# Hybrid transformer layer: two gated FFNs around pooling, forget-gate and memory attention

A Trainium2 kernel in Tile, and a series of changes to it. Each change is traced through the code, then its result is given.

The kernel runs 256 token rows as two tiles of 128 partitions through a gated FFN, a mixer with three gated branches and a second gated FFN. Every fp32 operand of the large products is split into a high and a low F32R part, and `pair_group` saves products by a seven-product scheme on the k pairs whose form pages exist, while `mm_group` uses plain products. The large weights stream through `wp`, long-lived pages share 30 slots of `pg`, short tiles share eight slots of `tp`, and all sums and transposes share the eight banks of `mp`. Small steps such as transposes, norms and attention stages wait in the deque `side` and are issued one at a time by `tick()` between matrix products. Data order between engines follows from the tracked accesses to each tile, so program order at build time decides which value a read sees.

## The inputs

The reference program's inputs, by name, type and shape:

~~~text
x: float32 [1, 256, 2048]
mem: float32 [1, 256, 2048]
ffn1_norm: float32 [1, 2048]
ffn1_w_gate_up: float32 [1, 2048, 11264]
ffn1_w_down: float32 [1, 5632, 2048]
mix_norm: float32 [1, 2048]
mem_norm: float32 [1, 2048]
w_in: float32 [1, 2048, 10256]
b_forget: float32 [1, 16]
pool_w: float32 [1, 4, 128, 128]
pool_scale: float32 [1, 512]
w_pool_up: float32 [1, 512, 2048]
fox_q_norm: float32 [1, 64]
fox_k_norm: float32 [1, 64]
w_fox_o: float32 [1, 1024, 2048]
w_mem_kv: float32 [1, 2048, 1024]
mem_q_norm: float32 [1, 128]
mem_k_norm: float32 [1, 128]
w_mem_o: float32 [1, 512, 2048]
w_out: float32 [1, 2048, 2048]
ffn2_norm: float32 [1, 2048]
ffn2_w_gate_up: float32 [1, 2048, 11264]
ffn2_w_down: float32 [1, 5632, 2048]
~~~

## The kernel

This version passes the check below.

~~~python
from collections import deque
from contextlib import ExitStack
import concourse.bass as bass
import concourse.tile as tile
from concourse import mybir
from concourse._compat import with_exitstack
from concourse.masks import make_identity
F32 = mybir.dt.float32
F32R = mybir.dt.float32r
I32 = mybir.dt.int32
AF = mybir.ActivationFunctionType
ALU = mybir.AluOpType
AX = mybir.AxisListType
P = 128
T = 2
S = 256
D = 2048
KD = D // P
FF = 5632
NFC = FF // 512
DOWN = (2, 5, 8, 11, 14)
MIXED = (3, 0, 4, 1, 5, 2, 6, 7)
KF = FF // P
EPS = 1e-6
WINDOWS = (2, 4, 8, 16)
MASKED = -1e30
MAGIC = float(0x5F3759DF)
@with_exitstack
def hybrid_layer(
    ctx: ExitStack,
    tc: tile.TileContext,
    x,
    mem,
    ffn1_norm,
    ffn1_w_gate_up,
    ffn1_w_down,
    mix_norm,
    mem_norm,
    w_in,
    b_forget,
    pool_w,
    pool_scale,
    w_pool_up,
    fox_q_norm,
    fox_k_norm,
    w_fox_o,
    w_mem_kv,
    mem_q_norm,
    mem_k_norm,
    w_mem_o,
    w_out,
    ffn2_norm,
    ffn2_w_gate_up,
    ffn2_w_down,
    out,
):
    nc = tc.nc
    PSUM = bass.MemoryType.PSUM
    cp = ctx.enter_context(tc.tile_pool(name="cp", bufs=1))
    pp = ctx.enter_context(tc.tile_pool(name="pg", bufs=30))
    wp = ctx.enter_context(tc.tile_pool(name="wp", bufs=3))
    tp = ctx.enter_context(tc.tile_pool(name="tp", bufs=8))
    st = ctx.enter_context(tc.tile_pool(name="st", bufs=2))
    mp = ctx.enter_context(tc.tile_pool(name="mp", bufs=8, space=PSUM))
    dp = ctx.enter_context(tc.tile_pool(name="dp", bufs=1, space=bass.MemoryType.DRAM))
    side = deque()
    pause = [lambda: None]
    def tick():
        if side:
            side.popleft()()
    def drain():
        while side:
            tick()
    def page(shape, dtype, name):
        return pp.tile([P, *shape], dtype, tag="p", name=name)
    def pages(n, shape, dtype, name):
        return [page(shape, dtype, name) for _ in range(n)]
    def bank(name):
        return mp.tile([P, 512], F32, tag="m", name=name)
    def temp(shape, name, dtype=F32):
        return tp.tile([P, *shape], dtype, tag="t", name=name)
    def aux(shape, name):
        return mp.tile([P, *shape], F32, tag="m", name=name)
    xv = x[0].rearrange("(t p) d -> p t d", p=P)
    xc = pages(4, [T, 512], F32, "xc")
    def load_x(c0, n):
        tc.keep_in_program_order(
            nc.sync.dma_start(out=xc[c0 // 512][:, :, c0 % 512 : c0 % 512 + n], in_=xv[:, :, c0 : c0 + n])
        )
    load_x(0, 256)
    rows0 = cp.tile([16, P], F32, name="rows0")
    nc.scalar.dma_start(out=rows0, in_=ffn1_norm[0].rearrange("(k p) -> k p", p=P))
    warm = temp([512], "warm")
    nc.gpsimd.memset(warm, 0.0)
    act = st.tile([P, 1], F32, tag="act", name="act", bufs=1)
    nc.scalar.activation(act, warm[:, :1], AF.Silu)
    pwarm = aux([512], "pwarm")
    for _ in range(2):
        nc.tensor.matmul(pwarm, warm[:, :P], warm, start=True, stop=True)
    ident = cp.tile([P, P], F32, name="ident")
    make_identity(nc, ident)
    cols0 = cp.tile([P, 16], F32, name="cols0")
    pcols0 = aux([16], "pcols0")
    nc.tensor.transpose(pcols0, rows0, ident[:16, :16])
    nc.vector.tensor_copy(cols0, pcols0)
    tri = cp.tile([P, S], F32, name="tri")
    nc.gpsimd.memset(tri, 1.0)
    nc.gpsimd.affine_select(
        out=tri, in_=tri, pattern=[[1, S]], compare_op=ALU.is_ge, fill=0.0, base=0, channel_multiplier=-1
    )
    mask = cp.tile([P, P], F32, name="mask")
    nc.gpsimd.memset(mask, 0.0)
    nc.gpsimd.affine_select(
        out=mask, in_=mask, pattern=[[-1, P]], compare_op=ALU.is_ge, fill=MASKED, base=0, channel_multiplier=1
    )
    inv = cp.tile([P, 16], F32, name="inv")
    nc.gpsimd.iota(
        inv, pattern=[[1, 16]], base=1, channel_multiplier=0, allow_small_or_imprecise_dtypes=True
    )
    cols = cp.tile([P, 56], F32, name="cols")
    bforget = cp.tile([P, 16], F32, name="bforget")
    rows = cp.tile([56, P], F32, name="rows")
    def small_loads():
        nc.vector.reciprocal(inv, inv)
        for i, g in enumerate((mix_norm, mem_norm, ffn2_norm)):
            nc.scalar.dma_start(out=rows[16 * i : 16 * i + 16, :], in_=g[0].rearrange("(k p) -> k p", p=P))
        nc.scalar.dma_start(out=rows[48:52, :], in_=pool_scale[0].rearrange("(k p) -> k p", p=P))
        for i, g in enumerate((fox_q_norm, fox_k_norm)):
            for r in range(2):
                nc.scalar.dma_start(out=rows[52 + i : 53 + i, 64 * r : 64 * r + 64], in_=g)
        for i, g in enumerate((mem_q_norm, mem_k_norm)):
            nc.scalar.dma_start(out=rows[54 + i : 55 + i, :], in_=g)
        nc.scalar.dma_start(out=bforget, in_=b_forget[0].partition_broadcast(P))
    def small_cols():
        pcols = aux([56], "pcols")
        nc.tensor.transpose(pcols, rows, ident[:56, :56])
        nc.vector.tensor_copy(cols, pcols)
    G_FFN1 = cols0
    G_MIX, G_MEM, G_FFN2 = (cols[:, 16 * i : 16 * i + 16] for i in range(3))
    G_POOL = cols[:, 48:52]
    G_FQ, G_FK, G_MQ, G_MK = (cols[:, 52 + i : 53 + i] for i in range(4))
    def rsqrt(ss, n, scale, name):
        v = st.tile([P, n], F32, tag=f"v{n}", name=name + "v")
        nc.vector.tensor_scalar(v, ss, scale, EPS, ALU.mult, ALU.add)
        y = st.tile([P, n], F32, tag=f"y{n}", name=name + "y", bufs=3)
        a = st.tile([P, n], F32, tag=f"a{n}", name=name + "a")
        ai = a.bitcast(I32)
        nc.vector.tensor_scalar(ai, v.bitcast(I32), 1, None, ALU.logical_shift_right)
        nc.vector.tensor_scalar(y.bitcast(I32), ai, -1.0, MAGIC, ALU.mult, ALU.add)
        for _ in range(3):
            nc.vector.tensor_tensor(a, y, y, ALU.mult)
            nc.vector.scalar_tensor_tensor(a, a, -0.5, v, ALU.mult, ALU.mult)
            nc.vector.scalar_tensor_tensor(y, a, 1.5, y, ALU.add, ALU.mult)
        return y
    def split(dst, j0, nj, src, gain=None):
        h, lo = dst[:, j0 : j0 + nj, 0, :], dst[:, j0 : j0 + nj, 1, :]
        if gain is None:
            nc.scalar.activation(h, src, AF.Copy)
            nc.vector.tensor_tensor(lo, src, h.bitcast(F32), ALU.subtract)
        else:
            nc.scalar.activation(h, src, AF.Copy, scale=gain)
            nc.vector.scalar_tensor_tensor(lo, src, gain, h.bitcast(F32), ALU.mult, ALU.subtract)
    def to_lhs_part(tiles, jj, src, gains, name):
        dst = page([2, 2, S], F32R, name)
        tiles.append(dst)
        ps = aux([2, S], name)
        for j in range(2):
            for t in range(T):
                k = 2 * jj + j
                nc.tensor.transpose(ps[:, j, t * P : (t + 1) * P], src(t)[:, k * P : (k + 1) * P], ident)
        if gains is None or isinstance(gains, float):
            split(dst, 0, 2, ps, gains)
        else:
            for j in range(2):
                k = 2 * jj + j
                split(dst, j, 1, ps[:, j : j + 1, :], gains[:, k : k + 1])
    def to_lhs(tiles, src, gains, name):
        return [lambda jj=jj: to_lhs_part(tiles, jj, src, gains, name) for jj in range(2)]
    def lhs_of(tiles):
        return lambda k, part, t: tiles[k // 2][:, k % 2, part, t * P : (t + 1) * P]
    def form_page(forms, tiles, j):
        xp = tiles[j]
        v, f = temp([2, S], "fv"), temp([4, P], "ff")
        nc.vector.tensor_tensor(v, xp[:, :, 0, :].bitcast(F32), xp[:, :, 1, :].bitcast(F32), ALU.add)
        a12, a22, a11, a21 = (v[:, kk, t * P : (t + 1) * P] for kk in range(2) for t in range(T))
        nc.vector.tensor_tensor(f[:, 0, :], a21, a22, ALU.subtract)
        nc.vector.tensor_tensor(f[:, 1, :], f[:, 0, :], a11, ALU.subtract)
        nc.vector.tensor_tensor(f[:, 2, :], a11, a21, ALU.subtract)
        nc.vector.tensor_tensor(f[:, 3, :], f[:, 1, :], a12, ALU.add)
        dst = page([2, 4, P], F32R, "form")
        nc.scalar.activation(dst[:, 0, :, :], f, AF.Copy)
        nc.vector.tensor_tensor(dst[:, 1, :, :], f, dst[:, 0, :, :].bitcast(F32), ALU.subtract)
        forms[j] = dst
    def parts(n):
        return (
            wp.tile([P, n], F32R, tag="wh", name="wh", bufs=5),
            wp.tile([P, n], F32R, tag="wl", name="wl", bufs=5),
        )
    def cut(dst, src):
        nc.scalar.activation(dst[0], src, AF.Copy)
        nc.vector.tensor_tensor(dst[1], src, dst[0].bitcast(F32), ALU.subtract)
    def add_product(ps, sides, wt, col, start, stop):
        for q, (part, i) in enumerate(((0, 0), (1, 0), (0, 1))):
            nc.tensor.matmul(
                ps, sides[part], wt[i][:, col : col + 512], start=start and q == 0, stop=stop and q == 2
            )
    def pair_group(w, c0, c1, lhs, forms, order, seven=None, hook=None, early=False, pieces=0):
        seven = list(forms) if seven is None else seven
        at = [i for i, u in enumerate(order) if u in seven]
        acc, terms = {}, {}
        def into(key, last):
            if key not in acc:
                acc[key] = bank("mm")
                return acc[key], True, last
            return acc[key], False, last
        for i, u in enumerate(order):
            end = i == len(order) - 1
            if hook:
                hook(i, u)
            raw = wp.tile([P, 2, 2, 512], F32, tag="raw", name="raw")
            step = 1 if i < pieces else 2
            for k in range(0, 2, step):
                for n, cc in enumerate((c0, c1)):
                    one = nc.sync.dma_start(
                        out=raw[:, n, k : k + step, :],
                        in_=w[(2 * u + k) * P : (2 * u + k + step) * P, cc : cc + 512].rearrange(
                            "(k p) c -> p k c", p=P
                        ),
                    )
                    if pieces:
                        tc.keep_in_program_order(one)
            if i < pieces:
                for kk in range(2):
                    for n in range(2):
                        wt = parts(512)
                        cut(wt, raw[:, n, kk, :])
                        for t in range(T):
                            ps, start, stop = into((t, n), False)
                            add_product(ps, [lhs(2 * u + kk, q, t) for q in range(2)], wt, 0, start, stop)
                    tick()
                continue
            if u not in seven:
                for n in range(2):
                    wt = parts(1024)
                    cut(wt, raw[:, n, :, :].rearrange("p k c -> p (k c)"))
                    for t in range(T):
                        for kk in range(2):
                            ps, start, stop = into((t, n), end and kk == 1)
                            add_product(ps, [lhs(2 * u + kk, q, t) for q in range(2)], wt, kk * 512, start, stop)
                    if not at or i > at[-1] or 1 < i < at[0] or (early and i == 0):
                        tick()
                continue
            last = i == at[-1]
            s = raw.rearrange("p n k c -> p (n k) c")
            plain = parts(1024)
            cut(plain, s[:, 0:2, :].rearrange("p s c -> p (s c)"))
            ta, tb = page([2, 512], F32, "ta"), page([2, 512], F32, "tb")
            nc.vector.tensor_tensor(ta, s[:, 3:4, :].to_broadcast([P, 2, 512]), s[:, 1:3, :], ALU.add)
            ha = (page([1024], F32R, "hah"), page([1024], F32R, "hal"))
            cut(ha, ta.rearrange("p s c -> p (s c)"))
            plain2 = parts(512)
            cut(plain2, s[:, 2, :])
            nc.vector.tensor_tensor(tb[:, 0, :], ta[:, 0, :], s[:, 2, :], ALU.add)
            nc.vector.tensor_tensor(tb[:, 1, :], tb[:, 0, :], s[:, 0, :], ALU.add)
            hb = (page([1024], F32R, "hbh"), page([1024], F32R, "hbl"))
            cut(hb, tb.rearrange("p s c -> p (s c)"))
            fm = lambda m: [forms[u][:, q, m, :] for q in range(2)]
            xq = lambda kk, t: [lhs(2 * u + kk, q, t) for q in range(2)]
            for key, sides, wt, col in (
                ("p1", xq(1, 0), plain, 512),
                ((0, 0), xq(0, 0), plain, 0),
                ("p5", fm(0), ha, 0),
                ("p7", fm(2), ha, 512),
                ((0, 1), fm(3), plain2, 0),
                ("p6", fm(1), hb, 0),
                ((1, 0), xq(0, 1), hb, 512),
            ):
                ps, start, stop = into(key, last if isinstance(key, str) else end)
                add_product(ps, sides, wt, col, start, stop)
            if last:
                a, u3, u4, v = (temp([512], n) for n in ("ua", "u3", "u4", "uv"))
                nc.scalar.activation(a, acc["p1"], AF.Copy)
                nc.vector.tensor_tensor(u3, acc["p6"], a, ALU.add)
                nc.vector.tensor_tensor(u4, acc["p5"], u3, ALU.subtract)
                nc.vector.tensor_tensor(u3, acc["p7"], u3, ALU.add)
                nc.vector.tensor_tensor(v, acc["p5"], u3, ALU.subtract)
                terms = {(0, 0): a, (1, 0): u3, (0, 1): u4, (1, 1): v}
        return acc, terms
    def mm_group(w, c0, kt, lhs, cols=((0, 512),), before=None):
        ncol = sum(n for _, n in cols)
        per, half = 2048 // ncol, 1024 // ncol
        ps = [[bank("mm") for _ in cols] for _ in range(T)]
        cuts = [0, 1, 2, 3, 4, 6, *range(8, kt + 1, per)] if before else [*range(0, kt, per), kt]
        for k0, k1 in zip(cuts, cuts[1:]):
            nk = k1 - k0
            if k0 % per == 0:
                whole = wp.tile([P, per, ncol], F32, tag="raw", name="raw")
            raw = whole[:, k0 % per : k0 % per + nk, :]
            load = nc.sync.dma_start(
                out=raw,
                in_=w[k0 * P : (k0 + nk) * P, c0 : c0 + ncol].rearrange("(k p) c -> p k c", p=P),
            )
            if before:
                tc.keep_in_program_order(load)
            if before:
                before(k0)
            for h0 in range(0, nk, half):
                nh = min(half, nk - h0)
                wh, wl = (b.rearrange("p (k c) -> p k c", c=ncol) for b in parts(half * ncol))
                rv, hv, lv = raw[:, h0 : h0 + nh, :], wh[:, :nh, :], wl[:, :nh, :]
                nc.scalar.activation(hv, rv, AF.Copy)
                nc.vector.tensor_tensor(lv, rv, hv.bitcast(F32), ALU.subtract)
                for t in range(T):
                    for kk in range(nh):
                        k = k0 + h0 + kk
                        for i, (o, n) in enumerate(cols):
                            for q, (part, wt) in enumerate(((0, wh), (0, wl), (1, wh))):
                                nc.tensor.matmul(
                                    ps[t][i][:, :n],
                                    lhs(k, part, t),
                                    wt[:, kk, o : o + n],
                                    start=k == 0 and q == 0,
                                    stop=k == kt - 1 and q == 2,
                                )
                tick()
        return ps
    def sumsq(ss, t, c, src):
        junk = temp([512], "junk")
        return nc.scalar.activation(junk, src, AF.Square, accum_out=ss[:, t, c : c + 1])
    def row_rstd(ss, name):
        r = st.tile([P, T], F32, tag="rr", name=name + "r")
        nc.vector.tensor_reduce(r, ss, axis=AX.X, op=ALU.add)
        return rsqrt(r, T, 1.0 / D, name)
    def sums(acc, terms, n):
        return [[acc[t, n]] + ([terms[t, n]] if terms else []) for t in range(T)]
    class Stream:
        def __init__(self, views):
            self.views, self.cur = views, {}
        def load(self, c):
            self.cur[c] = page([T, 512], F32, "xr")
            nc.sync.dma_start(out=self.cur[c], in_=self.views[c])
        def added(self, c, ps):
            xr = self.cur.pop(c)
            for t in range(T):
                for one in ps[t]:
                    nc.vector.tensor_tensor(xr[:, t, :], one, xr[:, t, :], ALU.add)
            return xr
    def residual(old, gains, name):
        ss = st.tile([P, T, 4], F32, tag="ss", name=name + "ss")
        kept = dp.tile([4, P, T * 512], F32, name=name + "d")
        tiles, rs = [], []
        def cb(c, ps):
            xr = old.added(c, ps)
            side.extend(to_lhs(tiles, lambda t: xr[:, t, :], gains[:, 4 * c : 4 * c + 4], name))
            for t in range(T):
                sumsq(ss, t, c, xr[:, t, :])
            nc.sync.dma_start(out=kept[c], in_=xr.rearrange("p t n -> p (t n)"))
            if c == 3:
                rs.append(row_rstd(ss, name))
        return cb, tiles, rs, Stream([kept[c].rearrange("p (t n) -> p t n", t=T) for c in range(4)])
    def form_steps(forms, tiles, n=3):
        return [lambda j=j: form_page(forms, tiles, j) for j in range(n)]
    def ffn(lx, forms, rs, wgu, wd, stream, cb, before=None):
        hid, flat = [], {}
        hdram = dp.tile([NFC - 1, P, 4 * S], F32, tag="hd", name="hd", bufs=2)
        rh = st.tile([P, T], F32, tag="rh", name="rh")
        def put(c, hd):
            dst = []
            def turn(jj):
                if jj == 0:
                    dst.append(page([4, S], F32, "hf"))
                ps = aux([2, S], "hid")
                for j in range(2):
                    for t in range(T):
                        k = 2 * jj + j
                        nc.tensor.transpose(ps[:, j, t * P : (t + 1) * P], hd[t][:, k * P : (k + 1) * P], ident)
                nc.scalar.activation(dst[0][:, 2 * jj : 2 * jj + 2, :], ps, AF.Copy)
                if jj == 1:
                    nc.sync.dma_start(out=hdram[c], in_=dst[0].rearrange("p k s -> p (k s)"))
            return [lambda: turn(0), lambda: turn(1)]
        def get(c):
            if c < NFC - 1:
                flat[c] = page([4, S], F32, "hg")
                nc.sync.dma_start(out=flat[c].rearrange("p k s -> p (k s)"), in_=hdram[c])
        def use(c):
            if c < NFC - 1:
                f = flat.pop(c)
                for jj in range(2):
                    hid.append(page([2, 2, S], F32R, "hid"))
                    split(hid[-1], 0, 2, f[:, 2 * jj : 2 * jj + 2, :])
        def gated(c, gate, up):
            hd = []
            for t in range(T):
                s = gate[t]
                if c == 0:
                    s = temp([512], "sg")
                nc.scalar.activation(s, gate[t], AF.Silu, scale=rs[0][:, t : t + 1])
                h = temp([512], "hd") if c == 0 else up[t]
                nc.vector.scalar_tensor_tensor(h, up[t], rh[:, t : t + 1], s, ALU.mult, ALU.mult)
                hd.append(h)
            return hd
        if before:
            ps, _ = pair_group(wgu, 0, FF, lx, {}, range(8), hook=before, pieces=2)
            nc.vector.tensor_scalar(rh, rs[0], 0.5, None, ALU.mult)
            up = [ps[t, 1] for t in range(T)]
            hd = gated(0, [ps[t, 0] for t in range(T)], up)
        else:
            pa = mm_group(wgu, 0, KD, lx)
            nc.vector.tensor_scalar(rh, rs[0], 0.5, None, ALU.mult)
            pb = mm_group(wgu, FF, KD, lx)
            hd = gated(0, [pa[t][0] for t in range(T)], [pb[t][0] for t in range(T)])
        side.extend(put(0, hd))
        for c in range(1, NFC):
            if c == NFC - 1:
                side.extend(put_last)
            acc, terms = pair_group(wgu, c * 512, FF + c * 512, lx, forms, MIXED)
            for n in range(2):
                for t in range(T):
                    d = terms[t, n]
                    nc.vector.tensor_tensor(d, acc[t, n], d, ALU.add)
            hd = gated(c, [terms[t, 0] for t in range(T)], [terms[t, 1] for t in range(T)])
            if c < NFC - 1:
                side.extend(put(c, hd))
            if c == NFC - 2:
                put_last = [lambda: get(0), lambda: get(1)]
        drain()
        use(0)
        last = to_lhs(hid, lambda t: hd[t], None, "hid")
        down = {}
        def first_block(i, u):
            if u % 2 == 0:
                c = u // 2
                if c + 2 < NFC - 1:
                    get(c + 2)
                if c + 1 < NFC - 1:
                    use(c + 1)
                elif c + 1 == NFC - 1:
                    for f in last:
                        f()
            if u + 1 in DOWN:
                form_page(down, hid, u + 1)
            if i == 17:
                stream.load(0)
                stream.load(1)
        def second_block(i, u):
            if i == 17:
                stream.load(2)
                stream.load(3)
        lh = lhs_of(hid)
        ps, terms = pair_group(wd, 0, 512, lh, down, range(KF // 2), DOWN, first_block)
        side.extend(pause * 6)
        for n in range(2):
            cb(n, sums(ps, terms, n))
        rest = [u for u in range(15) if u not in DOWN]
        order = [*range(15, 22), rest[0], *(u for both in zip(DOWN, rest[1:6]) for u in both), *rest[6:]]
        ps, terms = pair_group(wd, 1024, 1536, lh, down, order, DOWN, second_block)
        side.extend(pause * 2)
        for n in range(2):
            cb(2 + n, sums(ps, terms, n))
    ss0 = st.tile([P, T, 4], F32, tag="ss", name="ss0")
    tiles0, rs0 = [], []
    def prepare(c, jj):
        to_lhs_part(tiles0, jj, lambda t: xc[c][:, t, :], G_FFN1[:, 4 * c : 4 * c + 4], "x0")
    def before(i, u):
        if i == 0:
            prepare(0, 0)
        if i == 1:
            load_x(256, 256)
            prepare(0, 1)
            load_x(512, 512)
        if i == 2:
            prepare(1, 0)
        if i == 3:
            load_x(1024, 512)
            prepare(1, 1)
        if i == 4:
            prepare(2, 0)
        if i == 5:
            load_x(1536, 512)
            prepare(2, 1)
        if i > 5:
            prepare(3, i - 6)
    def row_sums(cs):
        for c in cs:
            for t in range(T):
                tc.keep_in_program_order(sumsq(ss0, t, c, xc[c][:, t, :]))
    side.extend(pause * 13)
    side.append(lambda: row_sums(range(4)) or rs0.append(row_rstd(ss0, "x0")))
    forms0 = {}
    side.appendleft(small_loads)
    side.extend(form_steps(forms0, tiles0))
    side.extend(pause * 3 + [small_cols])
    s0 = Stream([xv[:, :, c * 512 : (c + 1) * 512] for c in range(4)])
    cb, x1, rs, s1 = residual(s0, G_MIX, "x1")
    lx = lhs_of(x1)
    ffn(lhs_of(tiles0), forms0, rs0, ffn1_w_gate_up[0], ffn1_w_down[0], s0, cb, before=before)
    def head_norm(buf, nh, name):
        width = buf[0].shape[1]
        hd = width // nh
        hs = st.tile([P, T, nh], F32, tag=f"hs{nh}", name=name + "hs")
        for t in range(T):
            for c in range(width // 512):
                cs = slice(c * 512, (c + 1) * 512)
                n = 512 // hd
                sq = temp([n, hd], "sq")
                nc.scalar.activation(sq, buf[t][:, cs].rearrange("p (h d) -> p h d", d=hd), AF.Square)
                nc.vector.tensor_reduce(hs[:, t, c * n : (c + 1) * n], sq, axis=AX.X, op=ALU.add)
        r = rsqrt(hs.rearrange("p t h -> p (t h)"), T * nh, 1.0 / hd, name)
        for t in range(T):
            b3 = buf[t].rearrange("p (h d) -> p h d", d=hd)
            rb = r[:, t * nh : (t + 1) * nh].unsqueeze(2).to_broadcast([P, nh, hd])
            nc.vector.tensor_tensor(b3, b3, rb, ALU.mult)
    def head_T(dst, buf, gain, scale, name):
        def step(jj):
            ps = aux([2, S], name)
            for j in range(2):
                for t in range(T):
                    k = 2 * jj + j
                    nc.tensor.transpose(ps[:, j, t * P : (t + 1) * P], buf[t][:, k * P : (k + 1) * P], ident)
            o = 2 * (jj % 2)
            nc.vector.tensor_scalar(dst[jj // 2][:, o : o + 2, :], ps, gain, scale, ALU.mult, ALU.mult)
        return [lambda jj=jj: step(jj) for jj in range(2 * len(dst))]
    def project(w, c0, ncol, lhs, r, name, forms=None):
        if ncol == 512:
            both = page([T, ncol], F32, name)
            buf = [both[:, t, :] for t in range(T)]
        else:
            buf = pages(T, [ncol], F32, name)
        if forms:
            acc, terms = pair_group(w, c0, c0 + 512, lhs, forms, MIXED)
            for g in range(2):
                for t in range(T):
                    d = terms[t, g]
                    nc.vector.tensor_tensor(d, acc[t, g], d, ALU.add)
                    nc.scalar.activation(
                        buf[t][:, g * 512 : (g + 1) * 512], d, AF.Copy, scale=r[0][:, t : t + 1]
                    )
            return buf
        for g in range(ncol // 512):
            ps = mm_group(w, c0 + g * 512, KD, lhs)
            for t in range(T):
                nc.scalar.activation(
                    buf[t][:, g * 512 : (g + 1) * 512], ps[t][0], AF.Copy, scale=r[0][:, t : t + 1]
                )
        return buf
    win = w_in[0]
    mraw, mt, rm = [], [], []
    ssm = st.tile([P, T, 4], F32, tag="ss", name="ssm")
    def load_mem():
        for t in range(T):
            mraw.append(pages(2, [2, 512], F32, "mraw"))
            for i in range(2):
                nc.sync.dma_start(
                    out=mraw[t][i],
                    in_=mem[0, t * P : (t + 1) * P, i * 1024 : (i + 1) * 1024].rearrange("p (c n) -> p c n", n=512),
                )
    forms1 = {}
    side.extend(form_steps(forms1, x1))
    side.append(load_mem)
    side.extend(pause)
    for c in range(4):
        side.extend(to_lhs(mt, lambda t, c=c: mraw[t][c // 2][:, c % 2, :], G_MEM[:, 4 * c : 4 * c + 4], "memT"))
        side.append(lambda c=c: [sumsq(ssm, t, c, mraw[t][c // 2][:, c % 2, :]) for t in range(T)])
    side.append(lambda: rm.append(row_rstd(ssm, "rm")))
    qf = project(win, 512, 1024, lx, rs, "qf")
    head_norm(qf, 16, "qf")
    qT = pages(2, [4, S], F32, "qT")
    side.extend(head_T(qT, qf, G_FQ, 0.125, "qT"))
    kf = project(win, 1536, 1024, lx, rs, "kf", forms1)
    drain()
    head_norm(kf, 16, "kf")
    kT = pages(2, [4, S], F32, "kT")
    side.extend(pause * 2 + head_T(kT, kf, G_FK, 1.0, "kT"))
    lm = lhs_of(mt)
    km = project(w_mem_kv[0], 0, 512, lm, rm, "km")
    head_norm(km, 4, "km")
    mkT = page([4, S], F32, "mkT")
    side.extend(pause * 4 + head_T([mkT], km, G_MK, 1.0, "mkT"))
    ps = mm_group(win, 3584, KD, lx, cols=((0, 264), (264, 264)))
    z = st.tile([P, T, 16], F32, tag="z", name="z", bufs=1)
    qm2 = page([T, 512], F32, "qm")
    qm = [qm2[:, t, :] for t in range(T)]
    for t in range(T):
        r = rs[0][:, t : t + 1]
        nc.vector.scalar_tensor_tensor(z[:, t, :], ps[t][0][:, :16], r, bforget, ALU.mult, ALU.add)
        nc.scalar.activation(qm[t][:, :248], ps[t][0][:, 16:264], AF.Copy, scale=r)
        nc.scalar.activation(qm[t][:, 248:], ps[t][1][:, :264], AF.Copy, scale=r)
    e = st.tile([P, T, 16], F32, tag="e", name="e", bufs=1)
    nc.vector.scalar_tensor_tensor(e, z, -1.0, z, ALU.mult, ALU.max)
    nc.scalar.activation(e, e, AF.Exp, scale=-1.0)
    u = st.tile([P, T, 16], F32, tag="u", name="u", bufs=1)
    lf = st.tile([P, T, 16], F32, tag="lf", name="lf", bufs=1)
    nc.vector.tensor_scalar(u, e, 1.0, None, ALU.add)
    nc.scalar.activation(lf, u, AF.Ln)
    nc.vector.scalar_tensor_tensor(e, u, -1.0, e, ALU.add, ALU.subtract)
    nc.vector.reciprocal(u, u)
    nc.vector.tensor_tensor(e, e, u, ALU.mult)
    nc.vector.tensor_tensor(e, lf, e, ALU.subtract)
    nc.vector.scalar_tensor_tensor(lf, z, 0.0, e, ALU.min, ALU.subtract)
    head_norm(qm, 4, "qm")
    cd = dp.tile([16, S], F32, name="cd")
    cq = st.tile([P, T, 16], F32, tag="cq", name="cq", bufs=1)
    cb2 = []
    def cumulate():
        pc = aux([S], "pc")
        nc.tensor.matmul(pc[:16, :P], lf[:, 0, :], tri[:, :P], start=True, stop=True)
        nc.tensor.matmul(pc[:16, P:], lf[:, 0, :], tri[:, P:], start=True, stop=False)
        nc.tensor.matmul(pc[:16, P:], lf[:, 1, :], tri[:, :P], start=False, stop=True)
        ncT = st.tile([16, S], F32, tag="ncT", name="ncT", bufs=1)
        nc.vector.tensor_scalar(ncT, pc[:16, :], -1.0, None, ALU.mult)
        nc.sync.dma_start(out=cd, in_=ncT)
        pq = aux([T, 16], "pq")
        nc.tensor.matmul(pq[:, 0, :], tri[:, :P], lf[:, 0, :], start=True, stop=True)
        nc.tensor.matmul(pq[:, 1, :], tri[:, P:], lf[:, 0, :], start=True, stop=False)
        nc.tensor.matmul(pq[:, 1, :], tri[:, :P], lf[:, 1, :], start=False, stop=True)
        nc.vector.tensor_copy(cq, pq)
    def spread():
        for i in range(4):
            cb2.append(page([4, S], F32, "cb"))
            nc.sync.dma_start(out=cb2[i], in_=cd[4 * i : 4 * i + 4, :].partition_broadcast(P))
    mqT = page([4, S], F32, "mqT")
    side.extend(pause * 2 + [cumulate])
    side.extend(head_T([mqT], qm, G_MQ, 1.0, "mqT"))
    side.append(spread)
    vm = project(w_mem_kv[0], 512, 512, lm, rm, "vm")
    drain()
    def staged(n, steps, gap):
        first, *rest = steps
        side.append(lambda: first(0))
        side.extend(pause)
        for i in range(n):
            if i + 1 < n:
                side.append(lambda i=i: first(i + 1))
            for f in rest:
                side.append(lambda f=f, i=i: f(i))
            side.extend(pause * gap)
    ym = pages(2, [2, 2, S], F32R, "ym")
    msc = 128.0**-0.5
    mpr, mpt = {}, {}
    def mem_logits(h):
        lg = aux([T, S], "mlg")
        for t in range(T):
            nc.tensor.matmul(lg[:, t, :], mqT[:, h, t * P : (t + 1) * P], mkT[:, h, :], start=True, stop=True)
        nm = st.tile([P, T], F32, tag="nm", name="nm")
        nc.vector.tensor_reduce(nm, lg, axis=AX.X, op=ALU.max, negate=True)
        nc.vector.tensor_scalar(nm, nm, msc, None, ALU.mult)
        rsum = st.tile([P, T], F32, tag="rsum", name="rsum")
        pr = mpr[h] = temp([T, S], "mpr")
        for t in range(T):
            nc.scalar.activation(
                pr[:, t, :], lg[:, t, :], AF.Exp, bias=nm[:, t : t + 1], scale=msc, accum_out=rsum[:, t : t + 1]
            )
        nc.vector.reciprocal(rsum, rsum)
        for t in range(T):
            nc.vector.tensor_scalar(pr[:, t, :], pr[:, t, :], rsum[:, t : t + 1], None, ALU.mult)
    def mem_turn(h):
        pr = mpr.pop(h)
        pt = aux([T, S], "mpt")
        for m in range(2):
            for t in range(T):
                nc.tensor.transpose(pt[:, m, t * P : (t + 1) * P], pr[:, t, m * P : (m + 1) * P], ident)
        mpt[h] = temp([T, S], "mptc")
        nc.scalar.copy(mpt[h], pt)
    def mem_values(h):
        ptc = mpt.pop(h)
        av = aux([S], "mav")
        for m in range(2):
            nc.tensor.matmul(av, vm[m][:, h * P : (h + 1) * P], ptc[:, m, :], start=m == 0, stop=m == 1)
        split(ym[h // 2], h % 2, 1, av.unsqueeze(1))
    side.extend(pause)
    staged(4, (mem_logits, mem_turn, mem_values), 0)
    ps = mm_group(win, 0, KD, lx)
    yp = pages(2, [2, 2, S], F32R, "yp")
    poolw = temp([4, P], "poolw")
    nc.sync.dma_start(out=poolw, in_=pool_w[0].rearrange("g c d -> c g d"))
    uf = []
    for t in range(T):
        u = temp([512], "uf")
        nc.scalar.activation(u, ps[t][0], AF.Copy, scale=rs[0][:, t : t + 1])
        uf.append(u)
    pooled = {}
    def pool_window(g):
        w = WINDOWS[g]
        pu = aux([S], "pu")
        for t in range(T):
            nc.tensor.transpose(pu[:, t * P : (t + 1) * P], uf[t][:, g * P : (g + 1) * P], ident)
        ua, sa, sb = (temp([16 + S], "pool") for _ in range(3))
        for b in (ua, sa, sb):
            nc.gpsimd.memset(b[:, :16], 0.0)
        nc.scalar.copy(ua[:, 16:], pu)
        cur, nxt, step = ua, sa, 1
        while step < w:
            nc.vector.tensor_tensor(nxt[:, 16:], cur[:, 16:], cur[:, 16 - step : 16 + S - step], ALU.add)
            cur, nxt = nxt, (sb if nxt is sa else sa)
            step *= 2
        nc.vector.scalar_tensor_tensor(
            nxt[:, 16 + w :], cur[:, 16 + w :], 1.0 / w, ua[:, 16 + w :], ALU.mult, ALU.subtract
        )
        nc.vector.tensor_tensor(nxt[:, 16 : 16 + w], cur[:, 16 : 16 + w], inv[:, :w], ALU.mult)
        nc.vector.tensor_tensor(nxt[:, 16 : 16 + w], nxt[:, 16 : 16 + w], ua[:, 16 : 16 + w], ALU.subtract)
        pooled[g] = nxt
    def pool_mix(g):
        pm = aux([S], "pm")
        nc.tensor.matmul(pm, poolw[:, g, :], pooled.pop(g)[:, 16:], start=True, stop=True)
        split(yp[g // 2], g % 2, 1, pm.unsqueeze(1), G_POOL[:, g : g + 1])
    side.append(lambda: pool_window(0))
    for g in range(4):
        if g < 3:
            side.append(lambda g=g: pool_window(g + 1))
        else:
            side.extend(pause)
        side.append(lambda g=g: pool_mix(g))
    vf = project(win, 2560, 1024, lx, rs, "vf")
    drain()
    yf = pages(4, [2, 2, S], F32R, "yf")
    fpr, fpt = {}, {}
    def fox_logits(pair):
        fpr[pair] = []
        lgs = [aux([3 * P], "flg") for _ in range(2)]
        halves = [(lg, slice(64 * i, 64 * i + 64)) for i, lg in enumerate(lgs)]
        for lg, hs in halves:
            nc.tensor.matmul(lg[:, :P], qT[pair // 4][hs, pair % 4, :P], kT[pair // 4][hs, pair % 4, :P], start=True, stop=True)
        for lg, hs in halves:
            nc.tensor.matmul(lg[:, P:], qT[pair // 4][hs, pair % 4, P:], kT[pair // 4][hs, pair % 4, :], start=True, stop=True)
        for i, lg in enumerate(lgs):
            h = 2 * pair + i
            ck = cb2[h // 4][:, h % 4, :]
            pr = temp([3 * P], "fpr")
            nc.vector.scalar_tensor_tensor(pr[:, :P], lg[:, :P], cq[:, 0, h : h + 1], ck[:, :P], ALU.add, ALU.add)
            nc.vector.scalar_tensor_tensor(pr[:, P:], lg[:, P:], cq[:, 1, h : h + 1], ck, ALU.add, ALU.add)
            diag = pr.rearrange("p (b k) -> p b k", k=P)[:, 0:3:2, :]
            nc.vector.tensor_tensor(diag, diag, mask.unsqueeze(1).to_broadcast([P, 2, P]), ALU.add)
            nm = st.tile([P, T], F32, tag="nm", name="nm")
            rsum = st.tile([P, T], F32, tag="rsum", name="rsum")
            parts = (pr[:, :P], pr[:, P:])
            for t in range(T):
                nc.vector.tensor_reduce(nm[:, t : t + 1], parts[t], axis=AX.X, op=ALU.max, negate=True)
            for t in range(T):
                nc.scalar.activation(
                    parts[t], parts[t], AF.Exp, bias=nm[:, t : t + 1], accum_out=rsum[:, t : t + 1]
                )
            nc.vector.reciprocal(rsum, rsum)
            for t in range(T):
                nc.vector.tensor_scalar(parts[t], parts[t], rsum[:, t : t + 1], None, ALU.mult)
            fpr[pair].append(pr)
    def fox_turn(pair):
        fpt[pair] = []
        for pr in fpr.pop(pair):
            pt = aux([3 * P], "fpt")
            for i in range(3):
                nc.tensor.transpose(pt[:, i * P : (i + 1) * P], pr[:, i * P : (i + 1) * P], ident)
            ptc = temp([3 * P], "fptc")
            nc.scalar.copy(ptc, pt)
            fpt[pair].append(ptc)
    def fox_values(pair):
        av = aux([S], "fav")
        for i, ptc in enumerate(fpt.pop(pair)):
            h = 2 * pair + i
            hs, vs = slice(64 * i, 64 * i + 64), slice(h * 64, h * 64 + 64)
            nc.tensor.matmul(av[hs, :P], vf[0][:, vs], ptc[:, :P], start=True, stop=True)
            nc.tensor.matmul(av[hs, P:], vf[0][:, vs], ptc[:, P : 2 * P], start=True, stop=False)
            nc.tensor.matmul(av[hs, P:], vf[1][:, vs], ptc[:, 2 * P :], start=False, stop=True)
        split(yf[pair // 2], pair % 2, 1, av.unsqueeze(1))
    staged(8, (fox_logits, fox_turn, fox_values), 0)
    acc = pages(4, [T, 512], F32, "acc")
    mg, formsg, forms2 = [], {}, {}
    branches = (
        (w_pool_up[0], 4, lhs_of(yp), 0),
        (w_mem_o[0], 4, lhs_of(ym), 2 * D),
        (w_fox_o[0], 8, lhs_of(yf), D),
    )
    for i, (w, kt, ly, off) in enumerate(branches):
        if i > 0:
            drain()
        for c0 in range(0, 4, 2):
            gates = {}
            def sigmoid(c, src):
                gates[c] = []
                for t in range(T):
                    g = src[t] if i > 0 else temp([512], "gate")
                    nc.scalar.activation(g, src[t], AF.Sigmoid, scale=rs[0][:, t : t + 1])
                    gates[c].append(g)
            def merge(c):
                py = mm_group(w, c * 512, kt, ly)
                for t in range(T):
                    a, g = acc[c][:, t, :], gates[c][t]
                    if i == 0:
                        nc.vector.tensor_tensor(a, py[t][0], g, ALU.mult)
                    else:
                        nc.vector.tensor_tensor(g, py[t][0], g, ALU.mult)
                        nc.vector.tensor_tensor(a, a, g, ALU.add)
                if i == 2:
                    side.extend(to_lhs(mg, lambda t, c=c: acc[c][:, t, :], None, "mg"))
            if i > 0:
                o = 4112 + off + c0 * 512
                pg, terms = pair_group(win, o, o + 512, lx, forms1, MIXED)
                for n in range(2):
                    for t in range(T):
                        d = terms[t, n]
                        nc.vector.tensor_tensor(d, pg[t, n], d, ALU.add)
                for n in range(2):
                    sigmoid(c0 + n, [terms[t, n] for t in range(T)])
                for n in range(2):
                    merge(c0 + n)
                if i == 2 and c0 == 0:
                    side.extend(form_steps(formsg, mg))
            else:
                for c in (c0, c0 + 1):
                    pg = mm_group(win, 4112 + off + c * 512, KD, lx)
                    sigmoid(c, [pg[t][0] for t in range(T)])
                    merge(c)
    cb, x2, rs, s2 = residual(s1, G_FFN2, "x2")
    lg = lhs_of(mg)
    for c in (0, 2):
        for n in range(2):
            s1.load(c + n)
        po, terms = pair_group(w_out[0], c * 512, c * 512 + 512, lg, formsg, MIXED, early=c == 0)
        if c == 2:
            side.extend(pause * 2)
        for n in range(2):
            cb(c + n, sums(po, terms, n))
    side.extend(form_steps(forms2, x2))
    def store(c, ps):
        o = s2.added(c, ps)
        for t in range(T):
            nc.sync.dma_start(out=out[0, t * P : (t + 1) * P, c * 512 : (c + 1) * 512], in_=o[:, t, :])
    ffn(lhs_of(x2), forms2, rs, ffn2_w_gate_up[0], ffn2_w_down[0], s2, store)
_INS = [
    "x", "mem", "ffn1_norm", "ffn1_w_gate_up", "ffn1_w_down", "mix_norm", "mem_norm", "w_in", "b_forget",
    "pool_w", "pool_scale", "w_pool_up", "fox_q_norm", "fox_k_norm", "w_fox_o", "w_mem_kv", "mem_q_norm",
    "mem_k_norm", "w_mem_o", "w_out", "ffn2_norm", "ffn2_w_gate_up", "ffn2_w_down",
]
_OUTS = [((1, 256, 2048), "float32")]
def kernel(**inputs):
    import numpy as _np
    import concourse.bacc as _bacc
    import concourse.tile as _tile
    from concourse import mybir as _mybir
    from concourse.bass_utils import run_bass_kernel_spmd as _run
    nc = _bacc.Bacc("TRN2", target_bir_lowering=False, num_devices=1)
    arrays, args = {}, []
    for name in _INS:
        a = _np.ascontiguousarray(inputs[name])
        arrays[f"in_{name}_dram"] = a
        args.append(nc.dram_tensor(f"in_{name}_dram", a.shape, _mybir.dt.from_np(a.dtype), kind="ExternalInput").ap())
    for i, (shape, dtype) in enumerate(_OUTS):
        dt = _mybir.dt.from_np(_np.dtype(dtype))
        args.append(nc.dram_tensor(f"out_{i}_dram", shape, dt, kind="ExternalOutput").ap())
    with _tile.TileContext(nc, schedule_with_timeline_sim=True) as tc:
        hybrid_layer(tc, *args)
    r = _run(nc, [arrays], core_ids=[0])
    got = tuple(r.results[0][f"out_{i}_dram"] for i in range(len(_OUTS)))
    return got[0]
~~~

## The check

Each version is built for the chip and then run in the instruction-level simulator with its race detector on. The run must end, and the outputs must be finite and agree with the reference within bounds. A version can fail by a data race (a PSUM bank conflict among them), a semaphore race, a deadlock, NaN or inf, wrong values, a read of memory that it has not written, or a refusal by the build. The simulator fills memory that was never written with NaN and refuses most reads of bytes that still belong to an earlier tile. Tile gives a tile its slot at its first write; tiles of one tag take their slots in the order in which the code first writes them, while other ready work may be reordered; a deadlock over slots is found when the kernel is built.

## Change 1, to the kernel above

~~~diff
--- before.py
+++ after.py
@@ -218,27 +218,11 @@
             if hook:
                 hook(i, u)
             raw = wp.tile([P, 2, 2, 512], F32, tag="raw", name="raw")
-            step = 1 if i < pieces else 2
-            for k in range(0, 2, step):
-                for n, cc in enumerate((c0, c1)):
-                    one = nc.sync.dma_start(
-                        out=raw[:, n, k : k + step, :],
-                        in_=w[(2 * u + k) * P : (2 * u + k + step) * P, cc : cc + 512].rearrange(
-                            "(k p) c -> p k c", p=P
-                        ),
-                    )
-                    if pieces:
-                        tc.keep_in_program_order(one)
-            if i < pieces:
-                for kk in range(2):
-                    for n in range(2):
-                        wt = parts(512)
-                        cut(wt, raw[:, n, kk, :])
-                        for t in range(T):
-                            ps, start, stop = into((t, n), False)
-                            add_product(ps, [lhs(2 * u + kk, q, t) for q in range(2)], wt, 0, start, stop)
-                    tick()
-                continue
+            for n, cc in enumerate((c0, c1)):
+                nc.sync.dma_start(
+                    out=raw[:, n, :, :],
+                    in_=w[2 * u * P : (2 * u + 2) * P, cc : cc + 512].rearrange("(k p) c -> p k c", p=P),
+                )
             if u not in seven:
                 for n in range(2):
                     wt = parts(1024)
~~~

The change drops the `pieces` branch of `pair_group`, so every k pair is loaded by two plain DMAs and multiplied by the common path, without `tc.keep_in_program_order` on the weight loads. Two things are to be checked: whether the ticks of the first group still fill `rs0` before `ffn` reads `rs[0]`, and whether each `(t, n)` bank of `acc` still gets one start and one stop.

The first call passes `{}` as `forms`, so `seven` and `at` are empty and `if not at or ...` holds at every `n`: eight k pairs tick twice, 16 ticks. `side` starts with `small_loads` and 13 pauses, so the `row_sums` entry is number 15 and runs at `i` = 7, `n` = 0. The hook called `load_x(1536, 512)` at `i` = 5, so all of `xc` has a writer by then. `rs0` is filled inside the group, and `rs[0]` is read after it.

The loads need no fixed order among themselves: `cut` reads the slice `raw[:, n, :, :]` that one DMA writes, and that tracked dependence holds it back.

Each of the four banks takes 8 × 2 × 3 = 48 products. `into` returns start only when it creates the key, at `i` = 0, `kk` = 0, and `add_product` keeps it for `q == 0`. `end and kk == 1` is true only at `i` = 7, and stop falls on `q == 2`. A `[P, 512]` fp32 tile fills a 2 KiB bank, so one sum's start clears no other sum.

Verdict: it passes the check.

Result: the version passed the check.

## Change 2, on top of change 1

~~~diff
--- before.py
+++ after.py
@@ -204,7 +204,7 @@
             nc.tensor.matmul(
                 ps, sides[part], wt[i][:, col : col + 512], start=start and q == 0, stop=stop and q == 2
             )
-    def pair_group(w, c0, c1, lhs, forms, order, seven=None, hook=None, early=False, pieces=0):
+    def pair_group(w, c0, c1, lhs, forms, order, seven=None, hook=None, early=False):
         seven = list(forms) if seven is None else seven
         at = [i for i, u in enumerate(order) if u in seven]
         acc, terms = {}, {}
@@ -383,16 +383,10 @@
                 nc.vector.scalar_tensor_tensor(h, up[t], rh[:, t : t + 1], s, ALU.mult, ALU.mult)
                 hd.append(h)
             return hd
-        if before:
-            ps, _ = pair_group(wgu, 0, FF, lx, {}, range(8), hook=before, pieces=2)
-            nc.vector.tensor_scalar(rh, rs[0], 0.5, None, ALU.mult)
-            up = [ps[t, 1] for t in range(T)]
-            hd = gated(0, [ps[t, 0] for t in range(T)], up)
-        else:
-            pa = mm_group(wgu, 0, KD, lx)
-            nc.vector.tensor_scalar(rh, rs[0], 0.5, None, ALU.mult)
-            pb = mm_group(wgu, FF, KD, lx)
-            hd = gated(0, [pa[t][0] for t in range(T)], [pb[t][0] for t in range(T)])
+        pa = mm_group(wgu, 0, KD, lx, before=before)
+        nc.vector.tensor_scalar(rh, rs[0], 0.5, None, ALU.mult)
+        pb = mm_group(wgu, FF, KD, lx)
+        hd = gated(0, [pa[t][0] for t in range(T)], [pb[t][0] for t in range(T)])
         side.extend(put(0, hd))
         for c in range(1, NFC):
             if c == NFC - 1:
@@ -445,34 +439,30 @@
     tiles0, rs0 = [], []
     def prepare(c, jj):
         to_lhs_part(tiles0, jj, lambda t: xc[c][:, t, :], G_FFN1[:, 4 * c : 4 * c + 4], "x0")
-    def before(i, u):
-        if i == 0:
+    def before(k0):
+        if k0 == 0:
             prepare(0, 0)
-        if i == 1:
+        elif k0 == 1:
             load_x(256, 256)
-            prepare(0, 1)
+        elif k0 == 3:
             load_x(512, 512)
-        if i == 2:
-            prepare(1, 0)
-        if i == 3:
+        elif k0 == 6:
             load_x(1024, 512)
-            prepare(1, 1)
-        if i == 4:
-            prepare(2, 0)
-        if i == 5:
+        elif k0 == 8:
             load_x(1536, 512)
-            prepare(2, 1)
-        if i > 5:
-            prepare(3, i - 6)
     def row_sums(cs):
         for c in cs:
             for t in range(T):
                 tc.keep_in_program_order(sumsq(ss0, t, c, xc[c][:, t, :]))
-    side.extend(pause * 13)
+    side.append(lambda: prepare(0, 1))
+    side.extend(pause)
+    for c in range(1, 4):
+        side.append(lambda c=c: prepare(c, 0))
+        side.append(lambda c=c: prepare(c, 1))
     side.append(lambda: row_sums(range(4)) or rs0.append(row_rstd(ss0, "x0")))
     forms0 = {}
-    side.appendleft(small_loads)
     side.extend(form_steps(forms0, tiles0))
+    side.append(small_loads)
     side.extend(pause * 3 + [small_cols])
     s0 = Stream([xv[:, :, c * 512 : (c + 1) * 512] for c in range(4)])
     cb, x1, rs, s1 = residual(s0, G_MIX, "x1")
@@ -775,7 +765,7 @@
                         nc.vector.tensor_tensor(a, a, g, ALU.add)
                 if i == 2:
                     side.extend(to_lhs(mg, lambda t, c=c: acc[c][:, t, :], None, "mg"))
-            if i > 0:
+            if i == 2:
                 o = 4112 + off + c0 * 512
                 pg, terms = pair_group(win, o, o + 512, lx, forms1, MIXED)
                 for n in range(2):
~~~

The change computes the first gate and up blocks with two `mm_group` calls, moves most `prepare` calls into `side`, and sends the second branch's gates through `mm_group`. Two things are to be checked: whether `load_x` has written the columns of `xc` that each `prepare` reads before it runs, and whether at most one tensor input of each `tensor_tensor` in `merge` lies in PSUM.

With `before` given, `cuts` is 0, 1, 2, 3, 4, 6, 8, 12, 16. The tick at `k0` = 0 pops `prepare(0, 1)`, which transposes columns 256 to 511 of `xc[0]`, yet `load_x(256, 256)` is called only at `k0` = 1. In the same way `prepare(1, 0)` runs at `k0` = 2, ahead of `load_x(512, 512)` at 3. These reads meet unwritten columns, a fault left for scheduling or simulation to find.

For `i` = 1 the test `if i == 2:` is false, so `pg = mm_group(...)` leaves the gates in banks of `mp`. `g = src[t] if i > 0 else temp([512], "gate")` still picks `src[t]`, so the sigmoid is written in place and `gates[c]` holds PSUM tiles. `py` in `merge` comes from `mm_group` as well. `nc.vector.tensor_tensor(g, py[t][0], g, ALU.mult)` thus has two PSUM tensor inputs. The PSUM page of the Trainium skill allows a VectorE instruction one. Its inputs can be tested as soon as the code issues the instruction, before anything is scheduled or simulated, so this fault is met first, in `merge(0)` of the second branch, and the build refuses it.

Verdict: the build refuses it.

Result: the version was refused by the build.

~~~text
AssertionError: tensor_tensor: in0 and in1 cannot both be in PSUM; an instruction reads at most one non-scalar input from PSUM (copy one to SBUF first)
  line 824, in kernel: hybrid_layer(tc, *args)
  line 785, in hybrid_layer: merge(c)
  line 764, in merge: nc.vector.tensor_tensor(g, py[t][0], g, ALU.mult)
~~~

## Change 3, on top of change 1

~~~diff
--- before.py
+++ after.py
@@ -204,7 +204,7 @@
             nc.tensor.matmul(
                 ps, sides[part], wt[i][:, col : col + 512], start=start and q == 0, stop=stop and q == 2
             )
-    def pair_group(w, c0, c1, lhs, forms, order, seven=None, hook=None, early=False, pieces=0):
+    def pair_group(w, c0, c1, lhs, forms, order, seven=None, hook=None, early=False):
         seven = list(forms) if seven is None else seven
         at = [i for i, u in enumerate(order) if u in seven]
         acc, terms = {}, {}
@@ -383,16 +383,10 @@
                 nc.vector.scalar_tensor_tensor(h, up[t], rh[:, t : t + 1], s, ALU.mult, ALU.mult)
                 hd.append(h)
             return hd
-        if before:
-            ps, _ = pair_group(wgu, 0, FF, lx, {}, range(8), hook=before, pieces=2)
-            nc.vector.tensor_scalar(rh, rs[0], 0.5, None, ALU.mult)
-            up = [ps[t, 1] for t in range(T)]
-            hd = gated(0, [ps[t, 0] for t in range(T)], up)
-        else:
-            pa = mm_group(wgu, 0, KD, lx)
-            nc.vector.tensor_scalar(rh, rs[0], 0.5, None, ALU.mult)
-            pb = mm_group(wgu, FF, KD, lx)
-            hd = gated(0, [pa[t][0] for t in range(T)], [pb[t][0] for t in range(T)])
+        pa = mm_group(wgu, 0, KD, lx, before=before)
+        nc.vector.tensor_scalar(rh, rs[0], 0.5, None, ALU.mult)
+        pb = mm_group(wgu, FF, KD, lx)
+        hd = gated(0, [pa[t][0] for t in range(T)], [pb[t][0] for t in range(T)])
         side.extend(put(0, hd))
         for c in range(1, NFC):
             if c == NFC - 1:
@@ -445,34 +439,29 @@
     tiles0, rs0 = [], []
     def prepare(c, jj):
         to_lhs_part(tiles0, jj, lambda t: xc[c][:, t, :], G_FFN1[:, 4 * c : 4 * c + 4], "x0")
-    def before(i, u):
-        if i == 0:
+    def before(k0):
+        if k0 == 0:
             prepare(0, 0)
-        if i == 1:
+        elif k0 == 1:
             load_x(256, 256)
-            prepare(0, 1)
+        elif k0 == 3:
             load_x(512, 512)
-        if i == 2:
-            prepare(1, 0)
-        if i == 3:
+        elif k0 == 6:
             load_x(1024, 512)
-            prepare(1, 1)
-        if i == 4:
-            prepare(2, 0)
-        if i == 5:
+        elif k0 == 8:
             load_x(1536, 512)
-            prepare(2, 1)
-        if i > 5:
-            prepare(3, i - 6)
     def row_sums(cs):
         for c in cs:
             for t in range(T):
                 tc.keep_in_program_order(sumsq(ss0, t, c, xc[c][:, t, :]))
-    side.extend(pause * 13)
+    side.extend(pause + [lambda: prepare(0, 1)] + pause)
+    for c in range(1, 4):
+        side.append(lambda c=c: prepare(c, 0))
+        side.append(lambda c=c: prepare(c, 1))
     side.append(lambda: row_sums(range(4)) or rs0.append(row_rstd(ss0, "x0")))
     forms0 = {}
-    side.appendleft(small_loads)
     side.extend(form_steps(forms0, tiles0))
+    side.append(small_loads)
     side.extend(pause * 3 + [small_cols])
     s0 = Stream([xv[:, :, c * 512 : (c + 1) * 512] for c in range(4)])
     cb, x1, rs, s1 = residual(s0, G_MIX, "x1")
@@ -761,7 +750,7 @@
             def sigmoid(c, src):
                 gates[c] = []
                 for t in range(T):
-                    g = src[t] if i > 0 else temp([512], "gate")
+                    g = src[t] if i == 2 else temp([512], "gate")
                     nc.scalar.activation(g, src[t], AF.Sigmoid, scale=rs[0][:, t : t + 1])
                     gates[c].append(g)
             def merge(c):
~~~

The change computes the first gate and up blocks with two `mm_group` calls, moves most `prepare` calls into `side`, and gives the second branch's gates their own `temp` tiles. Two things are to be checked: whether each `prepare` runs after its `load_x` and before `lhs` indexes its page of `tiles0`, and whether the eight slots of `tp` hold `terms` and the gates together.

`cuts` is 0, 1, 2, 3, 4, 6, 8, 12, 16, giving ten ticks: one per trip up to `k0` = 6, then two each at 8 and 12. Tick 1 is a pause and tick 2, at `k0` = 1, is `prepare(0, 1)`, after `load_x(256, 256)` of that trip. Ticks 4, 6 and 8 run `prepare(1, 0)`, `prepare(2, 0)` and `prepare(3, 0)` at `k0` = 3, 6 and 8, each after that trip's `load_x`.
Page 1 of `tiles0` exists from tick 2 and is indexed at `k0` = 2; pages 2 to 7 come at ticks 4 to 9, each ahead of its k pair. Tick 10 fills `rs0` before `rs[0]` is read.

At `i` = 1 `drain()` has emptied `side`, and nothing refills it there. `pair_group` takes four `tp` tiles as `terms`, and two `sigmoid` calls take four gates: eight of eight slots. A term's last reader is the activation into its gate. The next `terms` wait at most on those activations and on gates whose readers in `merge` were issued earlier, so no circle forms.

Verdict: it passes the check.

Result: the version passed the check.

## Change 4, on top of change 3

~~~diff
--- before.py
+++ after.py
@@ -19,6 +19,8 @@
 FF = 5632
 NFC = FF // 512
 DOWN = (2, 5, 8, 11, 14)
+FIRST = (2, 5, 8, 11, 14, 17)
+EARLY = (0, 3, 1, 4, 2, 5, 6, 7)
 MIXED = (3, 0, 4, 1, 5, 2, 6, 7)
 KF = FF // P
 EPS = 1e-6
@@ -316,18 +318,22 @@
         nc.vector.tensor_reduce(r, ss, axis=AX.X, op=ALU.add)
         return rsqrt(r, T, 1.0 / D, name)
     def sums(acc, terms, n):
-        return [[acc[t, n]] + ([terms[t, n]] if terms else []) for t in range(T)]
+        return [([terms[t, n]] if terms else []) + [acc[t, n]] for t in range(T)]
     class Stream:
         def __init__(self, views):
             self.views, self.cur = views, {}
         def load(self, c):
             self.cur[c] = page([T, 512], F32, "xr")
             nc.sync.dma_start(out=self.cur[c], in_=self.views[c])
-        def added(self, c, ps):
+        def added(self, c, ps, done=None):
             xr = self.cur.pop(c)
             for t in range(T):
                 for one in ps[t]:
-                    nc.vector.tensor_tensor(xr[:, t, :], one, xr[:, t, :], ALU.add)
+                    cuts = (0, 256, 512) if done and c == 3 and t == T - 1 and one is ps[t][-1] else (0, 512)
+                    for a, b in zip(cuts, cuts[1:]):
+                        nc.vector.tensor_tensor(xr[:, t, a:b], one[:, a:b], xr[:, t, a:b], ALU.add)
+                        if done and one is ps[t][-1]:
+                            done(xr, t, a, b)
             return xr
     def residual(old, gains, name):
         ss = st.tile([P, T, 4], F32, tag="ss", name=name + "ss")
@@ -415,12 +421,14 @@
                 elif c + 1 == NFC - 1:
                     for f in last:
                         f()
-            if u + 1 in DOWN:
+            if u + 1 in FIRST:
                 form_page(down, hid, u + 1)
             if i == 17:
                 stream.load(0)
                 stream.load(1)
         def second_block(i, u):
+            if i in (3, 5):
+                form_page(down, hid, 9 if i == 3 else 12)
             if i == 17:
                 stream.load(2)
                 stream.load(3)
@@ -430,8 +438,10 @@
         for n in range(2):
             cb(n, sums(ps, terms, n))
         rest = [u for u in range(15) if u not in DOWN]
-        order = [*range(15, 22), rest[0], *(u for both in zip(DOWN, rest[1:6]) for u in both), *rest[6:]]
-        ps, terms = pair_group(wd, 1024, 1536, lh, down, order, DOWN, second_block)
+        more = (*DOWN, 9, 12)
+        rest = [u for u in rest if u not in more]
+        order = [*range(16, 22), rest[0], *(u for both in zip(more, rest[1:]) for u in both), 15]
+        ps, terms = pair_group(wd, 1024, 1536, lh, down, order, more, second_block)
         side.extend(pause * 2)
         for n in range(2):
             cb(2 + n, sums(ps, terms, n))
@@ -500,7 +510,7 @@
         else:
             buf = pages(T, [ncol], F32, name)
         if forms:
-            acc, terms = pair_group(w, c0, c0 + 512, lhs, forms, MIXED)
+            acc, terms = pair_group(w, c0, c0 + 512, lhs, forms, EARLY)
             for g in range(2):
                 for t in range(T):
                     d = terms[t, g]
@@ -538,7 +548,7 @@
     qf = project(win, 512, 1024, lx, rs, "qf")
     head_norm(qf, 16, "qf")
     qT = pages(2, [4, S], F32, "qT")
-    side.extend(head_T(qT, qf, G_FQ, 0.125, "qT"))
+    side.extend(pause * 2 + head_T(qT, qf, G_FQ, 0.125, "qT"))
     kf = project(win, 1536, 1024, lx, rs, "kf", forms1)
     drain()
     head_norm(kf, 16, "kf")
@@ -750,7 +760,7 @@
             def sigmoid(c, src):
                 gates[c] = []
                 for t in range(T):
-                    g = src[t] if i == 2 else temp([512], "gate")
+                    g = src[t] if i > 0 else temp([512], "gate")
                     nc.scalar.activation(g, src[t], AF.Sigmoid, scale=rs[0][:, t : t + 1])
                     gates[c].append(g)
             def merge(c):
@@ -794,9 +804,11 @@
             cb(c + n, sums(po, terms, n))
     side.extend(form_steps(forms2, x2))
     def store(c, ps):
-        o = s2.added(c, ps)
-        for t in range(T):
-            nc.sync.dma_start(out=out[0, t * P : (t + 1) * P, c * 512 : (c + 1) * 512], in_=o[:, t, :])
+        def done(xr, t, a, b):
+            nc.sync.dma_start(
+                out=out[0, t * P : (t + 1) * P, c * 512 + a : c * 512 + b], in_=xr[:, t, a:b]
+            )
+        s2.added(c, ps, done)
     ffn(lhs_of(x2), forms2, rs, ffn2_w_gate_up[0], ffn2_w_down[0], s2, store)
 _INS = [
     "x", "mem", "ffn1_norm", "ffn1_w_gate_up", "ffn1_w_down", "mix_norm", "mem_norm", "w_in", "b_forget",
~~~

The change adds form pages 17, 9 and 12 to the down projection, reorders its second block, uses `EARLY` in `project`, and stores the output in pieces through `done`. Two things are to be checked: whether the 30 slots of `pg` suffice for the second block beside `hid` and `down`, and whether `done` stores every piece of `xr` only after its last addend.

When the second block starts, `pg` holds 22 `hid` pages, five `down` pages still to be read and two `xr` pages. `down[17]` is written but never read, since `more` lacks 17, so it keeps no slot. The entries 16 to 21 and 0 release seven `hid` pages, and `second_block` adds forms 9 and 12. The ten ticks at `i` = 2 to 6 run six pauses and four `to_lhs` steps, which take four pages and end both `xr`. At `i` = 7 the count is 15 + 7 + 4 = 26. `ta`, `hah`, `hal`, `tb` take the four free slots. `hbh` and `hbl` wait for `ta` and for the `"p5"` and `"p7"` products, which come before `"p6"` and need no further page. In the second `ffn`, `store` takes no page.

`sums` now lists `terms[t, n]` first and `acc[t, n]` last. `done` runs only under `one is ps[t][-1]`, after the `tensor_tensor` on the same `a:b`, and the DMA reads what that add wrote. The cuts cover 0 to 512 once, split at 256 only for `c` = 3, `t` = 1.

Verdict: it passes the check.

Result: the version passed the check.

## Change 5, on top of change 3

~~~diff
--- before.py
+++ after.py
@@ -19,6 +19,7 @@
 FF = 5632
 NFC = FF // 512
 DOWN = (2, 5, 8, 11, 14)
+EARLY = (0, 3, 1, 4, 2, 5, 6, 7)
 MIXED = (3, 0, 4, 1, 5, 2, 6, 7)
 KF = FF // P
 EPS = 1e-6
@@ -316,7 +317,7 @@
         nc.vector.tensor_reduce(r, ss, axis=AX.X, op=ALU.add)
         return rsqrt(r, T, 1.0 / D, name)
     def sums(acc, terms, n):
-        return [[acc[t, n]] + ([terms[t, n]] if terms else []) for t in range(T)]
+        return [([terms[t, n]] if terms else []) + [acc[t, n]] for t in range(T)]
     class Stream:
         def __init__(self, views):
             self.views, self.cur = views, {}
@@ -421,6 +422,8 @@
                 stream.load(0)
                 stream.load(1)
         def second_block(i, u):
+            if i in (3, 5):
+                form_page(down, hid, 9 if i == 3 else 12)
             if i == 17:
                 stream.load(2)
                 stream.load(3)
@@ -430,8 +433,10 @@
         for n in range(2):
             cb(n, sums(ps, terms, n))
         rest = [u for u in range(15) if u not in DOWN]
-        order = [*range(15, 22), rest[0], *(u for both in zip(DOWN, rest[1:6]) for u in both), *rest[6:]]
-        ps, terms = pair_group(wd, 1024, 1536, lh, down, order, DOWN, second_block)
+        more = (*DOWN, 9, 12)
+        rest = [u for u in rest if u not in more]
+        order = [*range(16, 22), rest[0], *(u for both in zip(more, rest[1:]) for u in both), 15]
+        ps, terms = pair_group(wd, 1024, 1536, lh, down, order, more, second_block)
         side.extend(pause * 2)
         for n in range(2):
             cb(2 + n, sums(ps, terms, n))
@@ -500,7 +505,7 @@
         else:
             buf = pages(T, [ncol], F32, name)
         if forms:
-            acc, terms = pair_group(w, c0, c0 + 512, lhs, forms, MIXED)
+            acc, terms = pair_group(w, c0, c0 + 512, lhs, forms, EARLY)
             for g in range(2):
                 for t in range(T):
                     d = terms[t, g]
@@ -538,7 +543,7 @@
     qf = project(win, 512, 1024, lx, rs, "qf")
     head_norm(qf, 16, "qf")
     qT = pages(2, [4, S], F32, "qT")
-    side.extend(head_T(qT, qf, G_FQ, 0.125, "qT"))
+    side.extend(pause * 2 + head_T(qT, qf, G_FQ, 0.125, "qT"))
     kf = project(win, 1536, 1024, lx, rs, "kf", forms1)
     drain()
     head_norm(kf, 16, "kf")
@@ -750,7 +755,7 @@
             def sigmoid(c, src):
                 gates[c] = []
                 for t in range(T):
-                    g = src[t] if i == 2 else temp([512], "gate")
+                    g = src[t] if i > 0 else temp([512], "gate")
                     nc.scalar.activation(g, src[t], AF.Sigmoid, scale=rs[0][:, t : t + 1])
                     gates[c].append(g)
             def merge(c):
~~~

The change forms pages 9 and 12 in `second_block`, reorders that block with `more`, uses `EARLY` in `project`, swaps the addends in `sums`, and writes the second branch's gates in place. Two things are to be checked: whether `order` names each of the 22 k pairs once with its `down` page already formed, and whether the 30 slots of `pg` suffice for that block.

`range(15)` without `DOWN`, 9 and 12 leaves `rest` = 0, 1, 3, 4, 6, 7, 10, 13. `zip(more, rest[1:])` pairs seven with seven, so `order` has 6 + 1 + 14 + 1 = 22 entries, each k pair once. Pages 2, 5, 8, 11 and 14 are formed in the first block under `if u + 1 in DOWN:`. `second_block` forms 9 at `i` = 3 and 12 at `i` = 5, and their turns come at `i` = 17 and 19. The final entry 15 is outside `more`, so all four sums get their stop there.

The block starts with 22 `hid`, five `down` and two `xr` pages, 29 of 30. Entries 16 to 21 and 0 release seven `hid` pages; two forms are added. Ten ticks at `i` = 2 to 6 run six pauses and four `to_lhs` steps, taking four pages and finishing both `xr`. At `i` = 7, 15 + 7 + 4 = 26 are held. `ta`, `hah`, `hal` and `tb` fit in the four left. `hbh` and `hbl` follow once `tb` has read `ta` and `"p5"` and `"p7"` have read `hah` and `hal`; none of these needs a later page.

Verdict: it passes the check.

Result: the version passed the check.

## Change 6, on top of change 3

~~~diff
--- before.py
+++ after.py
@@ -750,7 +750,7 @@
             def sigmoid(c, src):
                 gates[c] = []
                 for t in range(T):
-                    g = src[t] if i == 2 else temp([512], "gate")
+                    g = src[t] if i > 0 else temp([512], "gate")
                     nc.scalar.activation(g, src[t], AF.Sigmoid, scale=rs[0][:, t : t + 1])
                     gates[c].append(g)
             def merge(c):
@@ -764,7 +764,7 @@
                         nc.vector.tensor_tensor(a, a, g, ALU.add)
                 if i == 2:
                     side.extend(to_lhs(mg, lambda t, c=c: acc[c][:, t, :], None, "mg"))
-            if i > 0:
+            if i == 2:
                 o = 4112 + off + c0 * 512
                 pg, terms = pair_group(win, o, o + 512, lx, forms1, MIXED)
                 for n in range(2):
~~~

The change computes the second branch's gates with `mm_group` in place of `pair_group` and applies their sigmoid in place on `src[t]`. Two things are to be checked: whether the eight banks of `mp` hold the gates together with the `py` banks of `merge`, and whether at most one tensor input of `nc.vector.tensor_tensor(g, py[t][0], g, ALU.mult)` lies in PSUM.

`mp` has eight banks of tag `"m"`. At `i` = 1 `drain()` has emptied `side`, and `merge` refills it only at `i == 2`, so ticks take no bank. One `pg` holds two banks and `py` two more, four in all, and the gates' last readers are in that column's own `merge`. The banks suffice.

For `i` = 1 `if i == 2:` is false, so `pg = mm_group(win, 4112 + off + c * 512, KD, lx)` returns tiles made by `bank("mm")`, and `sigmoid(c, [pg[t][0] for t in range(T)])` receives them as `src`. `g = src[t] if i > 0 else temp([512], "gate")` selects the bank itself, and the activation writes it in place. `gates[c]` therefore holds PSUM tiles. In `merge`, `py[t][0]` is a bank from `mm_group` too, and the branch for `i` other than 0 issues `nc.vector.tensor_tensor(g, py[t][0], g, ALU.mult)`. Both tensor inputs lie in PSUM. The PSUM page of the Trainium skill allows one and says that a chip reads the second as zeros. The build refuses the instruction at `merge(0)` of the second branch.

Verdict: the build refuses it.

Result: the version was refused by the build.

~~~text
AssertionError: tensor_tensor: in0 and in1 cannot both be in PSUM; an instruction reads at most one non-scalar input from PSUM (copy one to SBUF first)
  line 823, in kernel: hybrid_layer(tc, *args)
  line 784, in hybrid_layer: merge(c)
  line 763, in merge: nc.vector.tensor_tensor(g, py[t][0], g, ALU.mult)
~~~
